# A change to a kernel

A Trainium2 kernel in Tile. Each change is traced through the code before it is run; then its result is given, and at the end why.

## The inputs

From the reference program:

~~~python
D_MODEL = 1024
BATCH = 1
SEQ = 1024
DEPTH = 2
N_META = 16
D_MIX = 1024
FOURIER_HEADS = 4
FOURIER_HEAD_DIM = 64
D_FOURIER = FOURIER_HEADS * FOURIER_HEAD_DIM
POOL_WINDOWS = (2, 4, 8, 16)
N_POOL_GROUPS = 4
POOL_GROUP_DIM = 64
D_POOL = N_POOL_GROUPS * POOL_GROUP_DIM
MLA_HEADS = 4
QK_NOPE_DIM = 128
QK_ROPE_DIM = 64
V_HEAD_DIM = 128
D_ATTN = MLA_HEADS * V_HEAD_DIM
Q_LORA_RANK = 384
KV_LORA_RANK = 256
ROPE_THETA = 10000.0
QUERY_BLOCK = 128
NORM_EPS = 1e-6
IN_SIZES = (D_FOURIER, D_FOURIER, D_POOL, D_POOL, Q_LORA_RANK, KV_LORA_RANK, QK_ROPE_DIM, D_ATTN)
D_IN = 2 * D_FOURIER + 2 * D_POOL + Q_LORA_RANK + KV_LORA_RANK + QK_ROPE_DIM + D_ATTN
DEPTH_2 = 1
PLE_DIM = 256
N_BRANCHES = 4
BRANCH_WIDTH = D_MODEL // 4
HEAD_DIM = 64
N_HEADS = BRANCH_WIDTH // HEAD_DIM
S5_GROUP_CH = 16
S5_GROUPS = BRANCH_WIDTH // S5_GROUP_CH
S5_STATE = 64
RWKV_DECAY_LORA = 64
RWKV_AAA_LORA = 64
RWKV_GATE_LORA = 128
D_FF = 4 * D_MODEL
QBLOCK = 128
LN_EPS = 1e-5
def setup_inputs(seed=0):
    out = dict(first_inputs(seed))
    for name, value in second_inputs(seed + 1).items():
        if name != "x":
            out[name + "_2"] = value
    return out
def setup_inputs(seed=0):
    import zlib
    import numpy as np
    out = dict(_drawn_inputs(seed))
    spreads = {}
    factors = {'q_norm_w': 3.501, 'kv_norm_w': 2.747}
    for name, (base, spread) in spreads.items():
        noise = np.random.default_rng([zlib.crc32(name.encode()), seed]).standard_normal(out[name].shape)
        drawn = base * np.exp(spread * noise) if base else spread * noise
        out[name] = __import__('jax').numpy.asarray(drawn.astype(out[name].dtype))
    for name, factor in factors.items():
        out[name] = (out[name] * factor).astype(out[name].dtype)
    return out
~~~

## The kernel

This version passes the check below. Parts that the changes do not touch are left out, as marked.

~~~python
import math
from contextlib import ExitStack, contextmanager
import numpy as np
import concourse.bacc as bacc
import concourse.bass as bass
import concourse.tile as tile
from concourse import bass_utils, mybir
from concourse.masks import make_identity
from concourse._compat import with_exitstack
F32 = mybir.dt.float32
F32R = mybir.dt.float32r
AF = mybir.ActivationFunctionType
ALU = mybir.AluOpType
AX = mybir.AxisListType
PSUM = bass.MemoryType.PSUM
DRAM = bass.MemoryType.DRAM
P = 128
# ... lines 18 to 23 left out
TCHUNK = [(0, 512), (512, 512)]
KT = 116
# ... lines 26 to 32 stand in the diff
NWEIGHT = 6
NLOAD = 2
class Core:
    def __init__(self, ctx, tc):
        self.tc = tc
        self.nc = tc.nc
        self.pool = ctx.enter_context(tc.tile_pool(name="slots", bufs=NSLOT))
        self.cp = ctx.enter_context(tc.tile_pool(name="consts", bufs=1))
        self.psum = ctx.enter_context(tc.tile_pool(name="banks", bufs=8, space=PSUM))
        self.dr = ctx.enter_context(tc.tile_pool(name="spill", bufs=1, space=DRAM))
        self.n = 0
        self.filler, self.debt = None, 0.0
        nc = self.nc
        self.ident = self.cp.tile([P, P], F32, name="ident")
        make_identity(nc, self.ident)
        self.ones = self.cp.tile([P, P], F32, name="ones")
        nc.vector.memset(self.ones, 1.0)
        self.eps = {}
        for v in (1e-6, 1e-5, 64e-5, 0.0):
            self.eps[v] = self.cp.tile([P, 1], F32, name=self.nm("eps"))
            nc.vector.memset(self.eps[v], v)
    @contextmanager
    def phase(self, name):
        old = self.cp
        with self.tc.tile_pool(name=name, bufs=1) as self.cp:
            yield
        self.cp = old
    def nm(self, s):
        self.n += 1
        return f"{s}_{self.n}"
    def slot(self, s, dt=F32):
        return self.pool.tile([P, W], dt, tag="s", name=self.nm(s), bufs=NSLOT)
    def temp(self, s, dt=F32):
        return self.pool.tile([P, W], dt, tag="t", name=self.nm(s), bufs=NTEMP)
    def side(self, s, dt=F32):
        return self.pool.tile([P, W], dt, tag="l", name=self.nm(s), bufs=NLOAD)
    def bank(self, s):
        return self.psum.tile([P, 512], F32, tag="b", name=self.nm(s), bufs=8)
    def load(self, s, ap):
        t = self.side(s)
        self.nc.sync.dma_start(out=t[:, : ap.shape[-1]], in_=ap)
        return t
    def feed(self, us):
        self.debt += us
        while self.filler is not None and self.debt > 0:
            t = next(self.filler, None)
            if t is None:
                self.filler = None
            else:
# ... lines 82 to 87 stand in the diff
        nc.vector.tensor_tensor(lo, src, hi.bitcast(F32), ALU.subtract)
    def split_new(self, s, src, n, new=None):
        new = new or self.slot
        hi = new(s + "h", F32R)
        lo = new(s + "l", F32R)
        self.split(hi[:, :n], lo[:, :n], src[:, :n])
        return hi, lo
    def weight(self, s, ap):
        part, k, m = ap.shape
        n = k * m
        new = lambda x, dt: self.pool.tile([P, 1040], dt, tag="w", name=self.nm(x), bufs=NWEIGHT)
        raw, hi, lo = new(s, F32), new(s + "h", F32R), new(s + "l", F32R)
        self.nc.sync.dma_start(out=raw[:part, :n].rearrange("p (k m) -> p k m", k=k), in_=ap)
        self.split(hi[:part, :n], lo[:part, :n], raw[:part, :n])
        return (
            hi[:part, :n].rearrange("p (k m) -> p k m", k=k),
            lo[:part, :n].rearrange("p (k m) -> p k m", k=k),
        )
    def mm3(self, out, a, b, start, stop):
        mm = self.nc.tensor.matmul
        mm(out, a[0], b[0], start=start, stop=False)
        mm(out, a[0], b[1], start=False, stop=False)
        mm(out, a[1], b[0], start=False, stop=stop)
    def proj(self, w, x, chunks, evac, off=0):
        wh, wl = w
        for c, (lo, n) in enumerate(chunks):
# ... lines 114 to 131 left out
    def squares(self, tiles, n, off=0):
        nc = self.nc
        acc = None
        for t in tiles:
            sq = self.temp("sq")
# ... lines 137 to 142 left out
    def inv_root(self, dst, acc, n, d, eps, floor=None, heads=None):
        nc = self.nc
        e = 1 if heads is None else 2
        m = P if n % P == 0 else KT
        nt = n // m
        r = self.cp.tile([P, 2 * 9], F32, tag="ir", name=self.nm("ir"), bufs=2)
        ps = self.bank("ms")
        for j in range(nt):
            rhs = self.ones[:, 0:1] if heads is None else heads
            nc.tensor.matmul(ps[:m, j * e : (j + 1) * e], acc[:, j * m : (j + 1) * m], rhs, start=True, stop=True)
        nc.scalar.activation(r[:m, : nt * e], ps[:m, : nt * e], AF.Sqrt, bias=self.eps[eps][:m], scale=1.0 / d)
# ... lines 154 to 167 stand in the diff
    def __init__(self, c, a, l):
        self.c, self.a = c, a
        nc = c.nc
        cs = c.temp("fcs")
        nc.sync.dma_start(out=cs[:, :256], in_=a["fourier_cs"])
        nc.sync.dma_start(out=cs[:, 256:512].rearrange("p (t m) -> p t m", t=2), in_=a["fourier_w"][l])
        self.cw = c.cp.tile([P, 512], F32, name=c.nm("fcw"), tag="fcw")
# ... lines 175 to 203 left out
    def finish(self, gate):
        c, nc, a = self.c, self.c.nc, self.a
        y = [c.temp("fy") for t in range(2)]
        for par in range(2):
# ... lines 208 to 227 left out
            for t in range(2):
# ... lines 229 to 243 left out
                yt = y[t]
# ... lines 245 to 304 left out
        def evac(i, lo, n, ps, g=g, t=t):
# ... lines 306 to 316 left out
class Mla:
    SCALE = (128 + 64) ** -0.5
# ... lines 319 to 345 left out
        scale = self.SCALE
# ... lines 347 to 397 left out
        new = c.slot if h % 2 == 0 else c.side
        kh, kl = new("kh", F32R), new("kl", F32R)
        out[h] = (kh, kl)
        for lo, n in NCHUNK:
# ... lines 402 to 412 left out
        mx = c.cp.tile([P, 8], F32, name=c.nm("mx"), tag="mx", bufs=12)
        parts = []
        for x, (lo, m) in enumerate(NCHUNK):
# ... lines 416 to 435 left out
        gn = sum(n for _, n in grp)
        g0 = grp[0][0]
# ... lines 438 to 440 left out
        ps = c.bank("rb")
        x = 0
        for (_, n), (p, mx) in zip(grp, tiles):
# ... lines 444 to 447 left out
        po = None
        def transposes(b):
            kts = list(range(b * kb, min(9, (b + 1) * kb)))
            if kts[0] % per == 0:
                pts["hl"] = (c.temp("pth", F32R), c.temp("ptl", F32R))
            hi, lo = pts["hl"]
            pt = c.bank("pt")
            x = 0
            for kt in kts:
                for (q0, n), (p, mx) in zip(grp, tiles):
                    nc.tensor.transpose(pt[:KT, x : x + n], p[:n, kt * KT : (kt + 1) * KT], c.ident[:n, :n])
                    x += n
            o = (kts[0] % per) * gn
            c.split(hi[:KT, o : o + x], lo[:KT, o : o + x], pt[:KT, :x])
            for j, kt in enumerate(kts):
                pts[kt] = (hi[:KT, o + j * gn : o + (j + 1) * gn], lo[:KT, o + j * gn : o + (j + 1) * gn])
        def product(b):
            for kt in range(b * kb, min(9, (b + 1) * kb)):
                vh, vl = vt[kt]
                vs = slice((h % 2) * P, (h % 2) * P + P)
                c.mm3(po[:, :gn], (vh[:, vs], vl[:, vs]), pts.pop(kt), kt == 0, kt == 8)
        nb = -(-9 // kb)
# ... lines 470 to 480 left out
    def attend(self, gate, late):
        ks, vts = {}, {0: [], 1: []}
        self.queries()
        for _ in self.keys(0, ks):
            pass
        for _ in self.values(0, vts[0]):
            pass
        lag = 3
        work, waiting = [], []
        slot = 0
        credit = 0.0
        for h in range(4):
            for gi, grp in enumerate(self.groups):
# ... lines 494 to 503 left out
                for q0, n in grp:
                    for _ in self.scores(h, ks[h], q0, n, tiles):
                        slot += 1
                        while waiting and waiting[0][0] <= slot:
                            work.append(waiting.pop(0)[1])
# ... lines 509 to 517 left out
                waiting.append((slot + lag, self.output(h, vts[h // 2], grp, tiles, gate[h])))
# ... lines 519 to 521 left out
        for g in work + [w for _, w in waiting]:
            for _ in g:
                pass
def first_half(c, a, vec, pconst):
# ... lines 526 to 528 left out
    for l in range(2):
# ... lines 530 to 533 left out
        hx = []
# ... lines 535 to 566 left out
        def project(f, silu=False, w=None):
            w = w or c.weight("wi", a["w_in"][l, f])
            t = c.slot("u")
            def evac(i, lo, n, ps):
                nc.vector.tensor_tensor(t[:, lo : lo + n], ps, r[:, lo : lo + n], ALU.mult)
                if silu:
                    nc.scalar.activation(t[:, lo : lo + n], t[:, lo : lo + n], AF.Silu)
            if w in ws:
                return t, evac
            c.proj(w, hx, NCHUNK, evac)
            return t
        at = Mla(c, a, l, last)
# ... lines 579 to 592 left out
        fg = [project(10 + f, True) for f in range(2)]
        py = [pool_prep(c, t, project(2 + t), pconst) for t in range(2)]
# ... lines 595 to 605 left out
        gate = [project(14 + f, True) for f in range(4)]
        del hx
        lo0, n0, chunks = (0, LP, NCHUNK) if not last else (NM, 1024, TCHUNK)
        mx = [None] * 8
# ... lines 610 to 643 left out
    fw = vec[:, 16:24]
# ... lines 645 to 648 left out
def attn_consts(c, a):
    t = c.cp.tile([P, 896], F32R, name="attn_const")
    c.nc.gpsimd.dma_start(out=t, in_=a["attn_const"])
    return {
        "mask_fox": t[:, 0:128],
        "mask_sb": t[:, 128:256],
        "identr": t[:, 256:384],
        "sel": t[:, 384:896],
        "ones": c.ones,
    }
class Heads:
    def __init__(self, c, project, wv, h, fox, consts, f_bias=None):
        self.c, self.fox, self.k = c, fox, consts
# ... lines 662 to 682 left out
        self.project = project
    def pair(self, p):
        c, nc = self.c, self.c.nc
        half = (slice(0, 64), slice(64, 128))
        qs = [c.slot("qa", F32R) for _ in range(2)]
        ks = [c.slot("ka", F32R) for _ in range(2)]
# ... lines 689 to 708 left out
    def forget(self, ff, bias):
# ... lines 710 to 720 left out
        nc.scalar.activation(e, e, AF.Exp, scale=-1.0)
        nc.vector.tensor_scalar(u, e, 1.0, None, ALU.add)
        nc.scalar.activation(l, u, AF.Ln)
        nc.vector.scalar_tensor_tensor(u, u, -1.0, e, ALU.add, ALU.subtract)
        nc.vector.tensor_tensor(l, l, u, ALU.subtract)
        nc.vector.scalar_tensor_tensor(x, x, 0.0, l, ALU.min, ALU.subtract)
        nc.vector.tensor_tensor_scan(e, self.k["ones"][:4, 0:1].to_broadcast([4, n]), x, 0.0, ALU.mult, ALU.add)
        c2 = c.slot("c2", F32R)
        nc.vector.memset(c2[:, :n].bitcast(F32), 0.0)
# ... lines 730 to 742 stand in the diff
            nc.tensor.matmul(o, qa[:, qs], ka[:, ks], start=True, stop=False)
            if lo + m == n:
                mk = self.k["mask_fox" if self.fox else "mask_sb"]
                nc.tensor.matmul(o[:, m - P :], self.k["identr"], mk, start=False, stop=False)
# ... lines 747 to 788 stand in the diff
                pts["hl"] = (c.temp("pth", F32R), c.temp("ptl", F32R))
            hi, lo = pts["hl"]
            pt = c.bank("pt")
            x = 0
# ... lines 793 to 804 stand in the diff
                vs = slice(h * 64, h * 64 + 64)
                ps = po[:64, q0:gn]
# ... lines 807 to 840 stand in the diff
    nc.sync.dma_start(out=t[:, :896], in_=a["rwkv_const"])
    names = ("m_strict", "m_incl", "m_16", "m_32", "bdmask")
    k = {n: t[:, i * P : (i + 1) * P] for i, n in enumerate(names)}
    k.update(bd64=k["bdmask"], eye16=t[:, 640:896])
    return k
class Rwkv:
    DEC = math.exp(-0.5)
    def __init__(self, c, a, project, vec, consts):
        self.c, self.a, self.project, self.vec, self.k = c, a, project, vec, consts
        nc = c.nc
        self.wa2 = c.cp.tile([P, 512], F32, name="wa2")
# ... lines 852 to 859 stand in the diff
        nc.vector.memset(t[:, 0:1], 0.0)
        def evac(i, lo, n, ps):
            nc.scalar.copy(t[:, 1 + lo : 1 + lo + n], ps)
        self.project(f, evac)
        nc.vector.tensor_tensor(d[:, :1024], t[:, 0:1024], t[:, 1:1025], ALU.subtract)
        nc.vector.scalar_tensor_tensor(
            x[:, :1024], d[:, :1024], self.vec["mu"][:, j : j + 1], t[:, 1:1025], ALU.mult, ALU.add
        )
        return x
    def headsum(self, src, evac):
        c, nc = self.c, self.c.nc
        for lo in (0, 512):
            ps = c.bank("hs")
            nc.tensor.matmul(ps, self.k["bd64"], src[:, lo : lo + 512], start=True, stop=True)
            evac(slice(lo, lo + 512), ps)
    def prepare(self, p):
# ... lines 876 to 882 stand in the diff
            ps = c.bank("lw")
            nc.tensor.matmul(ps, self.wa2[0:64, p * P : p * P + P], self.wa[0:64, t], start=True, stop=True)
            nc.scalar.activation(cs[:, t], ps, AF.Sigmoid, bias=col("w0"))
# ... lines 886 to 912 stand in the diff
        self.headsum(pr, lambda t, ps: nc.vector.tensor_tensor(bonus[:, t], ps, v[:, t], ALU.mult))
        bt, kt = c.slot("bt"), c.slot("kt")
        nc.gpsimd.tensor_tensor(al[:, T], al[:, T], kk[:, T], ALU.mult)
        nc.vector.tensor_tensor(bt[:, T], al[:, T], e2[:, T], ALU.mult)
        nc.vector.tensor_tensor(kt[:, T], k[:, T], e2[:, T], ALU.mult)
        ar = [c.slot("ar") for _ in range(2)]
# ... lines 919 to 960 left out
    def half(self, p, i, z, y):
        c, nc, K = self.c, self.c.nc, self.k
        t0 = i * 512
# ... lines 964 to 968 left out
        for rows, uo, ro in ((bt, ut, mr), (kt, ku, kr)):
            for b2 in range(2):
# ... lines 971 to 980 left out
                for e in range(2):
                    v = ps[e].rearrange("p (b j t) -> p b j t", b=2, j=2)
                    for j, (o, mk) in enumerate(((uo, "m_strict"), (ro, "m_incl"))):
                        nc.vector.tensor_tensor(
                            m4(o, P)[:, 2 * b2 : 2 * b2 + 2, e, :],
                            v[:, :, j, :],
# ... lines 987 to 992 stand in the diff
        ch = lambda x: x.rearrange("p (c t) -> p c t", t=64)
        bk = c.temp("bk")
        nc.vector.tensor_tensor(ch(bk[:, 0:512]), ch(bt[:, t0 : t0 + 512]), lam, ALU.mult)
        nc.vector.tensor_tensor(ch(bk[:, 512:1024]), ch(kt[:, t0 : t0 + 512]), lam, ALU.mult)
        rhs = c.temp("rhs")
        def tokens(src, dst):
            ps = c.bank("tt")
# ... lines 1000 to 1011 left out
        ps = c.bank("kv")
# ... lines 1013 to 1017 left out
        for e in range(2):
            nc.scalar.copy(m4(rhs, P)[:, :, e, he[1 - e]], v[:, :, e, :])
        n16, n32, xt, w = c.temp("n16"), c.temp("n32"), c.temp("xt"), c.temp("w")
        q4 = lambda x: x.rearrange("p (m t) -> p m t", m=4)
        def by4(mm, evac):
            for g in range(2):
                ps = c.bank("x")
                for j in range(4):
# ... lines 1026 to 1031 stand in the diff
        mul = lambda x, yy: lambda o, s: nc.tensor.matmul(o, x[:, s], yy[:, s], start=True, stop=True)
# ... lines 1033 to 1038 stand in the diff
        by4(mul(xt, w), lambda t, ps: nc.vector.tensor_tensor(x2[:, t], ps, xd[:, t], ALU.add))
        by4(mul(w, xt), add(xt))
# ... lines 1041 to 1047 left out
        pr, py = c.bank("pr"), c.bank("py")
# ... lines 1049 to 1055 left out
        q = lambda x: x.rearrange("p (b t) -> p b t", b=4)
# ... lines 1057 to 1062 stand in the diff
                for e in range(2):
# ... lines 1064 to 1070 left out
            nc.vector.tensor_tensor(
                q4(gt[:, par * 512 : par * 512 + 512]), q4(ps), K["bdmask"].unsqueeze(1).to_broadcast([P, 4, P]), ALU.mult
# ... lines 1073 to 1078 stand in the diff
                rows = he[par]
                o = ps[he[e], 0:64]
                f = slice(b * P + e * 64, b * P + e * 64 + 64)
                nc.tensor.matmul(
                    o, vb[rows, 512 + f.start : 512 + f.stop], a6[rows, b, e, he[1 - e]], start=True, stop=False
                )
                nc.tensor.matmul(o, kb[rows, f], vb[rows, f], start=False, stop=z is None)
            nz = c.cp.tile([P, 64], F32, name=c.nm("z"), tag="z", bufs=4)
# ... lines 1087 to 1102 left out
        nc.vector.tensor_tensor(y[:, t0 + s : t0 + 512], py[:, s:512], ry[:, 512 + s : 1024], ALU.add)
        return z
    def norm(self, p, y):
        c, nc, vec = self.c, self.c.nc, self.vec
        T = slice(0, 1024)
        col = lambda n: vec[n][:, p : p + 1]
# ... lines 1109 to 1118 stand in the diff
            t = slice(lo, lo + 512)
            ps = c.bank("g2")
# ... lines 1121 to 1129 stand in the diff
                k = 2 * p + i
                self.dgather = c.dr.tile([8, 8, 16, 16], F32, name=f"dg{k}")
                self.dscatter = c.dr.tile([8, 8, 16, 16], F32, name=f"ds{k}")
                z = self.half(p, i, z, y)
            self.norm(p, y)
            out(p, y)
class S5:
    T = 128
# ... lines 1138 to 1146 left out
    def parameters(self):
# ... lines 1148 to 1155 left out
        dt, mag, ang, k, si, co = (next(w) for _ in range(6))
# ... lines 1157 to 1162 left out
        for part in TURN:
# ... lines 1164 to 1166 left out
        nc.scalar.activation(co, ang, AF.Sin, scale=0.5)
        TT(co, co, co, ALU.mult)
        v.tensor_scalar(co, co, -2.0, 1.0, ALU.mult, ALU.add)
        nr, li, den, t1, fre, fim = (next(w) for _ in range(6))
# ... lines 1171 to 1189 left out
        cc = c.slot("s5c")
        nc.scalar.copy(cc[:, 0:256], bc[:, 512:768])
        nc.scalar.activation(cc[:, 256:512], bc[:, 768:1024], AF.Copy, scale=-1.0)
        self.cc = cc
# ... lines 1194 to 1202 left out
        self.bz = [c.slot("s5z") for _ in range(2)]
        ps = c.bank("s5t")
        for x in range(4):
            nc.tensor.transpose(ps[:, x * P : (x + 1) * P], bb[:, x * P : (x + 1) * P], c.ident)
        for r in range(2):
            g.memset(self.bz[r][:, :1024], 0.0)
            for s in range(2):
                for j in range(4):
                    rows = slice(32 * j, 32 * j + 32)
# ... lines 1212 to 1214 left out
        T = self.T
# ... lines 1216 to 1218 left out
        C, S, M, X = tv(cosT), tv(sinT), tv(magT), tv(tm)
# ... lines 1220 to 1222 left out
        while n < T:
            b = lambda x: x[:, :, n - 1 : n].to_broadcast([P, 8, n])
            lo, hi, th = slice(0, n), slice(n, 2 * n), slice(0, n)
            TT(C[:, :, hi], C[:, :, lo], b(C), ALU.mult)
            TT(X[:, :, th], S[:, :, lo], b(S), ALU.mult)
            TT(C[:, :, hi], C[:, :, hi], X[:, :, th], ALU.subtract)
            TT(S[:, :, hi], S[:, :, lo], b(C), ALU.mult)
            TT(X[:, :, th], C[:, :, lo], b(S), ALU.mult)
            TT(S[:, :, hi], S[:, :, hi], X[:, :, th], ALU.add)
            n *= 2
# ... lines 1233 to 1300 stand in the diff
            nc.scalar.activation(y[s][:, :1024], y[s][:, :1024], AF.Gelu_apprx_tanh)
        yx = [c.split_new("yg", y[s], 1024, c.temp) for s in range(2)]
        for s in range(2):
            w = c.weight("glu", self.a["s5_glu"][s])
            sg = c.temp("sg")
            def evac(i, lo, n, ps):
                t = slice(lo, lo + n)
# ... lines 1308 to 1313 stand in the diff
    hx = [c.split_new("x", x2[k], 1024) for k in range(8)]
    del x2[:]
# ... lines 1316 to 1352 stand in the diff
        for p in range(2):
# ... lines 1354 to 1360 stand in the diff
            t = merged[f] if first else c.slot("mt")
# ... lines 1362 to 1364 left out
            c.proj(c.weight("wb", a["w_branch"][n, f]), yx, TCHUNK, evac)
            if not first:
                nc.gpsimd.tensor_tensor(merged[f][:, T], merged[f][:, T], t[:, T], ALU.add)
    mx = []
# ... lines 1369 to 1385 left out
    hx = []
# ... lines 1387 to 1435 left out
def layer_norm(c, ts, g, b):
    nc = c.nc
    for lo in (0, 512):
        t = slice(lo, lo + 512)
        ps = c.bank("lm")
# ... lines 1441 to 1443 left out
        for f in range(8):
            nc.vector.scalar_tensor_tensor(ts[f][:, t], ps, -1.0 / 1024, ts[f][:, t], ALU.mult, ALU.add)
            sq = c.temp("lsq")
# ... lines 1447 to 1475 left out
def first_constants():
# ... lines 1477 to 1486 left out
    hi, lo = _round12(tab)
# ... lines 1488 to 1491 left out
    cs = np.zeros((P, 256))
# ... lines 1493 to 1538 left out
    st = lambda f: np.stack([f(l) for l in range(2)])
# ... lines 1540 to 1556 left out
    fox = np.where(i[None, :] <= i[:, None], 0.0, -1e30)
# ... lines 1558 to 1563 left out
    same = lambda n: s // n == t // n
    rwkv = [
        same(64) & (s < t),
        same(64) & (s <= t),
        same(32) & (s // 16 > t // 16),
        same(64) & (s // 32 > t // 32),
        same(64),
# ... lines 1571 to 1619 left out
    bias = np.zeros((P, 1), w["fox_f_bias"].dtype)
# ... lines 1621 to 1623 left out
        "w_in_2": _wtiles(w["w_in"], [ar(s, s + P) for s in starts]),
        "w_fv": _vtiles(w["w_in"][:, 768:1028]),
        "w_sv": _vtiles(w["w_in"][:, 2564:2820]),
# ... lines 1627 to 1639 left out
    t = c.cp.tile([P, sum(VEC2_COLS) + 1], F32, name="vec2")
    c.nc.sync.dma_start(out=t, in_=ap)
    vec, x = {}, 0
    for (n, _), w in zip(VEC2, VEC2_COLS):
# ... lines 1644 to 1657 left out
    vec2 = load_vec2(c, a["vec2"])
# ... lines 1659 to 1665 left out
def kernel(**inputs):
# ... lines 1667 to 1671 left out
    for name in IN_NAMES:
        v = np.ascontiguousarray(host[name])
        arrays[f"in_{name}_dram"] = v
        args.append(nc.dram_tensor(f"in_{name}_dram", v.shape, mybir.dt.from_np(v.dtype), kind="ExternalInput").ap())
    args.append(nc.dram_tensor("out_0_dram", (8, P, 1024), F32, kind="ExternalOutput").ap())
# ... lines 1677 to 1681 left out
~~~

## The check

Each version is built for the chip and then run in the instruction-level simulator with its race detector on. The run must end, and the outputs must be finite and agree with the reference within bounds. A version can fail by a data race, a semaphore race, a deadlock, NaN or inf, wrong values, a read of memory that it has not written, or a refusal by the build. The simulator fills memory that was never written with NaN and refuses most reads of bytes that still belong to an earlier tile. Tile gives a tile its slot at its first write; tiles of one tag take their slots in the order in which the code first writes them, while other ready work may be reordered; a deadlock over slots is found when the kernel is built.

## Change 1, to the kernel above

~~~diff
--- before.py
+++ after.py
@@ -26,7 +26,6 @@
 TURN = (6.28125, 0.001934051513671875, 1.2556659146094242e-06)
 PI_BELOW = 3.1415925
 ALPHA = 2.0**0.25
-SPILLED = (0, 2)
 MLP_CHUNKS = (6, 6, 5, 5, 5, 5)
 NSLOT = 29
 NTEMP = 11
@@ -82,6 +81,8 @@
                 self.debt -= t
         if self.filler is None:
             self.debt = 0.0
+    def drain(self):
+        self.feed(1e9)
     def split(self, hi, lo, src):
         nc = self.nc
         nc.scalar.copy(hi, src)
@@ -154,14 +155,17 @@
         if floor is not None:
             nc.vector.tensor_scalar(r[:m, : nt * e], r[:m, : nt * e], floor, None, ALU.max)
         nc.vector.reciprocal(r[:m, : nt * e], r[:m, : nt * e])
+        if heads is not None:
+            nc.vector.tensor_copy(
+                dst[:, :n].rearrange("p (j e) -> p j e", e=64), r[:, : 2 * nt].unsqueeze(2).to_broadcast([P, 2 * nt, 64])
+            )
         per = 512 // m
         for j0 in range(0, nt, per):
             ps = self.bank("mb")
             k = min(per, nt - j0)
             for j in range(j0, j0 + k):
                 o = ps[:, (j - j0) * m : (j - j0 + 1) * m]
-                col = r[:m, j * e : (j + 1) * e]
-                lhs = col.to_broadcast([m, P]) if e == 1 else col.unsqueeze(2).to_broadcast([m, 2, 64])
+                lhs = r[:m, j : j + 1].to_broadcast([m, P]) if heads is None else dst[:, j * P : (j + 1) * P]
                 nc.tensor.matmul(o, lhs, self.ident[:m, :m], start=True, stop=True)
             nc.scalar.copy(dst[:, j0 * m : j0 * m + k * m], ps[:, : k * m])
 class Fourier:
@@ -730,13 +734,15 @@
         nc.scalar.copy(c2[0:4, :n], e)
         nc.vector.tensor_tensor(c2[32:36, :n], e, c2[0:4, :n].bitcast(F32), ALU.subtract)
         self.c2 = c2
-    def scores(self, qk, h, i):
+    def scores(self, qk, h, i, tiles):
         c, nc = self.c, self.c.nc
         (qa, me), (ka, kl) = qk
         qs = slice(i * P, (i + 1) * P)
         n = (i + 1) * P
         parts = []
-        for lo in range(0, n, 512):
+        if self.fox:
+            mx = c.cp.tile([P, 6], F32, name=c.nm("mx"), tag="mx", bufs=8)
+        for x, lo in enumerate(range(0, n, 512)):
             m = min(512, n - lo)
             ks = slice(lo, lo + m)
             o = c.bank("sc")[:, :m]
@@ -747,42 +753,43 @@
             if self.fox:
                 nc.tensor.matmul(o, self.k["sel"][:, h * P : (h + 1) * P], self.c2[:, ks], start=False, stop=False)
             nc.tensor.matmul(o, qa[me, qs], kl[me, ks], start=False, stop=True)
-            parts.append((lo, m, o))
-        return parts, n
-    def weights(self, qk, h, i):
+            parts.append((ks, o))
+            if self.fox:
+                nc.vector.tensor_reduce(mx[:, x : x + 1], o, AX.X, ALU.max, negate=True)
+            if lo + m == n:
+                p = c.temp("p")
+                if self.fox:
+                    self.exponentials(p, parts, mx)
+                    tiles.append((i, p, mx))
+                else:
+                    self.sticks(p, parts, n)
+                    tiles.append((i, p, None))
+            yield m * (3 if self.fox else 2) * 0.42e-3
+    def exponentials(self, p, parts, mx):
+        nc = self.c.nc
+        if len(parts) == 2:
+            nc.vector.tensor_tensor(mx[:, 0:1], mx[:, 0:1], mx[:, 1:2], ALU.min)
+        for x, (ks, o) in enumerate(parts):
+            nc.scalar.activation(p[:, ks], o, AF.Exp, bias=mx[:, 0:1], accum_out=mx[:, 2 + x : 3 + x])
+        if len(parts) == 2:
+            nc.vector.tensor_tensor(mx[:, 2:3], mx[:, 2:3], mx[:, 3:4], ALU.add)
+        nc.vector.reciprocal(mx[:, 4:5], mx[:, 2:3])
+    def sticks(self, p, parts, n):
         c, nc = self.c, self.c.nc
-        parts, n = self.scores(qk, h, i)
-        p = c.temp("p")
-        if self.fox:
-            mx = c.cp.tile([P, 6], F32, name=c.nm("mx"), tag="mx", bufs=8)
-            for x, (lo, m, ps) in enumerate(parts):
-                nc.vector.tensor_reduce(mx[:, x : x + 1], ps, AX.X, ALU.max, negate=True)
-            if len(parts) == 2:
-                nc.vector.tensor_tensor(mx[:, 0:1], mx[:, 0:1], mx[:, 1:2], ALU.min)
-            for x, (lo, m, ps) in enumerate(parts):
-                nc.scalar.activation(
-                    p[:, lo : lo + m], ps, AF.Exp, bias=mx[:, 0:1], accum_out=mx[:, 2 + x : 3 + x]
-                )
-            if len(parts) == 2:
-                nc.vector.tensor_tensor(mx[:, 2:3], mx[:, 2:3], mx[:, 3:4], ALU.add)
-            nc.vector.reciprocal(mx[:, 4:5], mx[:, 2:3])
-            nc.vector.tensor_scalar(p[:, :n], p[:, :n], mx[:, 4:5], None, ALU.mult)
-        else:
-            r = c.temp("rest")
-            for lo, m, ps in parts:
-                nc.scalar.activation(r[:, 1 + lo : 1 + lo + m], ps, AF.Sigmoid, scale=-1.0)
-                nc.scalar.activation(p[:, lo : lo + m], ps, AF.Sigmoid)
-            nc.vector.memset(r[:, n + 1 : n + 2], 1.0)
-            nc.vector.tensor_tensor_scan(
-                r[:, n:0:-1], r[:, n:0:-1], self.k["ones"][:, 0:1].to_broadcast([P, n]), 1.0, ALU.mult, ALU.mult
-            )
-            nc.gpsimd.tensor_tensor(p[:, :n], p[:, :n], r[:, 2 : n + 2], ALU.mult)
-        return p
-    def output(self, h, tiles, ptiles, y):
+        r = c.temp("rest")
+        for ks, o in parts:
+            nc.scalar.activation(r[:, 1 + ks.start : 1 + ks.stop], o, AF.Sigmoid, scale=-1.0)
+            nc.scalar.activation(p[:, ks], o, AF.Sigmoid)
+        nc.vector.memset(r[:, n + 1 : n + 2], 1.0)
+        nc.vector.tensor_tensor_scan(
+            r[:, n:0:-1], r[:, n:0:-1], self.k["ones"][:, 0:1].to_broadcast([P, n]), 1.0, ALU.mult, ALU.mult
+        )
+        nc.gpsimd.tensor_tensor(p[:, :n], p[:, :n], r[:, 2 : n + 2], ALU.mult)
+    def output(self, h, group, y):
         c, nc = self.c, self.c.nc
+        tiles = [i for i, _, _ in group]
         g0, gn = tiles[0], len(tiles) * P
         nk = tiles[-1] + 1
-        po = c.bank("po")
         pts = {}
         def transposes(b):
             if b % 2 == 0:
@@ -793,12 +800,13 @@
             o = (b % 2) * 512
             for kt in range(2 * b, min(nk, 2 * b + 2)):
                 x0 = x
-                for i, p in zip(tiles, ptiles):
+                for i, p, _ in group:
                     if kt <= i:
                         nc.tensor.transpose(pt[:, x : x + P], p[:, kt * P : (kt + 1) * P], c.ident)
                         x += P
                 pts[kt] = (hi[:, o + x0 : o + x], lo[:, o + x0 : o + x], gn - (x - x0))
             c.split(hi[:, o : o + x], lo[:, o : o + x], pt[:, :x])
+            return x / P * 0.107
         def product(b):
             for kt in range(2 * b, min(nk, 2 * b + 2)):
                 (ph, pl, q0), (vh, vl) = pts.pop(kt), self.v[kt]
@@ -807,34 +815,60 @@
                 nc.tensor.matmul(ps, vh[:, vs], ph, start=(kt == 0), stop=False)
                 nc.tensor.matmul(ps, vl[:, vs], ph, start=False, stop=False)
                 nc.tensor.matmul(ps, vh[:, vs], pl, start=False, stop=(kt == nk - 1))
+            return 6 * gn * 0.42e-3
         nb = -(-nk // 2)
         d = 2
+        yt = y[h // 2][(h % 2) * 64 : (h % 2) * 64 + 64, g0 * P : g0 * P + gn]
+        po = None
         for b in range(nb + d):
+            t = 0.0
             if b < nb:
-                transposes(b)
+                t += transposes(b)
+            if b == min(1, nb - 1) and self.fox:
+                rb = c.bank("rb")
+                for x, (_, _, mx) in enumerate(group):
+                    nc.tensor.matmul(
+                        rb[:64, x * P : x * P + P], mx[:, 4:5].to_broadcast([P, 64]), c.ident, start=True, stop=True
+                    )
+                nc.scalar.copy(yt, rb[:64, :gn])
+                t += 0.107 * len(group)
             if b >= d:
-                product(b - d)
-            yield
-        nc.scalar.copy(y[h // 2][(h % 2) * 64 : (h % 2) * 64 + 64, g0 * P : g0 * P + gn], po[:64, :gn])
-        yield
-    def attend(self, y):
-        pending, left = None, 0
+                if po is None:
+                    po = c.bank("po")
+                t += product(b - d)
+            if b == nb + d - 1:
+                if self.fox:
+                    nc.vector.tensor_tensor(yt, po[:64, :gn], yt, ALU.mult)
+                else:
+                    nc.scalar.copy(yt, po[:64, :gn])
+            yield t
+    def attend(self, y, idle):
+        c = self.c
+        work, clock, credit = [], 0.0, 0.0
+        def spend(t):
+            nonlocal clock, credit
+            clock += t
+            c.feed(t * idle)
+            credit = min(credit + t * 1.1, 3.0)
+            while work and work[0][0] <= clock and credit > 0:
+                u = next(work[0][1], None)
+                if u is None:
+                    work.pop(0)
+                else:
+                    clock += u
+                    credit -= u
         for h in range(4):
             if h % 2 == 0:
                 qk = self.pair(h // 2)
-            for tiles in ((6, 7), (4, 5), (2, 3), (0, 1)):
-                ptiles = []
-                for j, i in enumerate(tiles):
-                    ptiles.append(self.weights(qk[h % 2], h, i))
-                    if pending is not None:
-                        share = -(-left // (len(tiles) - j))
-                        for _ in range(share):
-                            next(pending, None)
-                        left -= share
-                pending = self.output(h, tiles, ptiles, y)
-                left = tiles[-1] // 2 + 1 + 3
-        for _ in pending:
-            pass
+            for g in ((6, 7), (4, 5), (2, 3), (0, 1)):
+                tiles = []
+                for i in g:
+                    for t in self.scores(qk[h % 2], h, i, tiles):
+                        spend(t)
+                work.append((clock + 2.0, self.output(h, tiles, y)))
+        for _, g in work:
+            for t in g:
+                c.feed(t * idle)
 def rwkv_consts(c, a):
     nc = c.nc
     t = c.slot("rwkv_const")
@@ -852,8 +886,6 @@
         nc.sync.dma_start(out=self.wa2, in_=a["rwkv_lora"])
         self.wa = self.shifted(12, 6, c.slot)
         nc.scalar.activation(self.wa[0:64, :1024], self.wa[0:64, :1024], AF.Tanh)
-        self.g1 = self.shifted(13, 7, c.slot)
-        nc.scalar.activation(self.g1[:, :1024], self.g1[:, :1024], AF.Sigmoid)
     def shifted(self, f, j, new):
         c, nc = self.c, self.c.nc
         t, d, x = c.temp("rp"), c.temp("rd"), new("rx")
@@ -876,7 +908,7 @@
         c, nc, vec = self.c, self.c.nc, self.vec
         col = lambda n: vec[n][:, p : p + 1]
         T = slice(0, 1024)
-        r, k, v = self.shifted(6 + p, p, c.temp), self.shifted(8 + p, 2 + p, c.temp), self.shifted(10 + p, 4 + p, c.slot)
+        k = self.shifted(8 + p, 2 + p, c.temp)
         cs, al = c.temp("cs"), c.temp("al")
         for lo in (0, 512):
             t = slice(lo, lo + 512)
@@ -886,27 +918,23 @@
             ps = c.bank("la")
             nc.tensor.matmul(ps, self.wa2[64:128, p * P : p * P + P], self.wa[64:128, t], start=True, stop=True)
             nc.scalar.activation(al[:, t], ps, AF.Sigmoid, bias=col("a0"))
-        mask = c.temp("mask")
-        nc.gpsimd.memset(mask[:, T], 1.0)
-        nc.gpsimd.memset(mask[:, 0:1024:64], 0.0)
-        nc.vector.tensor_tensor_scan(cs[:, T], mask[:, T], cs[:, T], 0.0, ALU.mult, ALU.add)
+        sq, rn = c.temp("sq"), c.temp("rn")
+        nc.scalar.activation(sq[:, T], k[:, T], AF.Square, scale=col("k_k"))
+        r = self.shifted(6 + p, p, c.temp)
+        c.inv_root(rn, sq, 1024, 1, 0.0, 1e-12, self.heads)
+        nc.vector.tensor_tensor_scan(cs[:, T], self.mask[:, T], cs[:, T], 0.0, ALU.mult, ALU.add)
         e1, e2 = c.temp("e1"), c.temp("e2")
         nc.vector.memset(e1[:, 0:1], 1.0)
         nc.scalar.activation(e1[:, 1:1025], cs[:, T], AF.Exp, scale=-self.DEC)
         nc.scalar.activation(e2[:, T], cs[:, T], AF.Exp, scale=self.DEC)
         self.lam = c.cp.tile([P, 16], F32, name=c.nm("lam"), tag="lam", bufs=2)
         nc.vector.tensor_copy(self.lam, e1[:, 64:1025:64])
-        sq = cs
-        nc.scalar.activation(sq[:, T], k[:, T], AF.Square, scale=col("k_k"))
-        rn = c.temp("rn")
-        self.headsum(sq, lambda t, ps: nc.scalar.activation(rn[:, t], ps, AF.Sqrt))
-        nc.vector.tensor_scalar(rn[:, T], rn[:, T], 1e-12, None, ALU.max)
-        nc.vector.reciprocal(rn[:, T], rn[:, T])
-        kk = c.temp("kk")
+        kk = sq
         nc.vector.scalar_tensor_tensor(kk[:, T], k[:, T], col("k_k"), rn[:, T], ALU.mult, ALU.mult)
         u = rn
-        nc.gpsimd.tensor_scalar(u[:, T], al[:, T], -1.0, col("k_a"), ALU.add, ALU.mult)
+        nc.vector.tensor_scalar(u[:, T], al[:, T], -1.0, col("k_a"), ALU.add, ALU.mult)
         nc.vector.scalar_tensor_tensor(k[:, T], u[:, T], 1.0, k[:, T], ALU.add, ALU.mult)
+        v = self.shifted(10 + p, 4 + p, c.slot)
         pr = u
         nc.vector.scalar_tensor_tensor(pr[:, T], r[:, T], col("r_k"), k[:, T], ALU.mult, ALU.mult)
         bonus = c.slot("bonus")
@@ -987,6 +1015,7 @@
                             K[mk].unsqueeze(1).to_broadcast([P, 2, P]),
                             ALU.mult,
                         )
+        c.feed(2)
         xd = self.block_inverse(ut)
         vb, kb = c.slot("vb"), c.temp("kb")
         lam = self.lam[:, 8 * i : 8 * i + 8].unsqueeze(2).to_broadcast([P, 8, 64])
@@ -1026,6 +1055,7 @@
                     m = 4 * g + j
                     mm(ps[:, j * P : (j + 1) * P], slice(m * P, (m + 1) * P))
                 evac(slice(g * 512, g * 512 + 512), ps)
+            c.feed(1)
         def lower(t, ps):
             for o, mk in ((n16, "m_16"), (n32, "m_32")):
                 nc.vector.tensor_tensor(q4(o[:, t]), q4(ps), K[mk].unsqueeze(1).to_broadcast([P, 4, P]), ALU.mult)
@@ -1033,6 +1063,7 @@
         add = lambda x: lambda t, ps: nc.vector.tensor_tensor(x[:, t], ps, x[:, t], ALU.add)
         cpy = lambda x: lambda t, ps: nc.scalar.copy(x[:, t], ps)
         by4(lambda o, s: nc.tensor.transpose(o, ut[:, s], c.ident), lower)
+        c.feed(22)
         by4(lambda o, s: nc.tensor.transpose(o, xd[:, s], c.ident), cpy(xt))
         by4(mul(n16, xd), cpy(w))
         x2 = c.temp("x2")
@@ -1057,6 +1088,7 @@
         nc.vector.tensor_tensor(q(ry[:, 0:512]), q(pr), a4[:, :, 1, :], ALU.add)
         nc.scalar.copy(ry[:, 512:1024], py)
         gt = c.slot("gt")
+        c.feed(1)
         for par in range(2):
             ps = c.bank("g")
             for b in range(4):
@@ -1073,6 +1105,7 @@
             )
         py = c.bank("py")
         for j in range(8):
+            c.feed(0.7)
             b, par = j // 2, j % 2
             ps = c.bank("z")
             for e in range(2):
@@ -1109,10 +1142,9 @@
         m, sq = c.temp("gm"), c.temp("gs")
         self.headsum(y, lambda t, ps: nc.vector.scalar_tensor_tensor(y[:, t], ps, -1.0 / 64, y[:, t], ALU.mult, ALU.add))
         nc.scalar.activation(sq[:, T], y[:, T], AF.Square)
-        self.headsum(
-            sq, lambda t, ps: nc.scalar.activation(m[:, t], ps, AF.Sqrt, bias=c.eps[64e-5], scale=1.0 / 64)
-        )
-        nc.vector.reciprocal(m[:, T], m[:, T])
+        c.feed(2)
+        c.inv_root(m, sq, 1024, 64, 64e-5, heads=self.heads)
+        c.feed(1)
         nc.vector.scalar_tensor_tensor(y[:, T], y[:, T], col("lnx_g"), m[:, T], ALU.mult, ALU.mult)
         nc.vector.scalar_tensor_tensor(y[:, T], y[:, T], col("lnx_b"), self.bonus[:, T], ALU.add, ALU.add)
         for lo in (0, 512):
@@ -1121,9 +1153,19 @@
             nc.tensor.matmul(ps, self.wa2[:, 256 + p * P : 256 + (p + 1) * P], self.g1[:, t], start=True, stop=True)
             nc.vector.tensor_tensor(y[:, t], ps, y[:, t], ALU.mult)
     def run(self, out):
-        c = self.c
+        c, nc = self.c, self.c.nc
+        self.heads = c.cp.tile([P, 2], F32, name="heads")
+        nc.vector.memset(self.heads, 0.0)
+        for e in range(2):
+            nc.vector.memset(self.heads[e * 64 : e * 64 + 64, e : e + 1], 1.0)
+        self.mask = c.temp("mask")
+        nc.vector.memset(self.mask[:, :1024], 1.0)
+        nc.vector.memset(self.mask[:, 0:1024:64], 0.0)
         for p in range(2):
             self.prepare(p)
+            if p == 0:
+                self.g1 = self.shifted(13, 7, c.slot)
+                nc.scalar.activation(self.g1[:, :1024], self.g1[:, :1024], AF.Sigmoid)
             y = c.slot("yr")
             z = None
             for i in range(2):
@@ -1233,68 +1275,85 @@
         v.tensor_copy(M, mag.unsqueeze(2).to_broadcast([P, 8, T]))
         v.memset(M[:, :, 0], 0.0)
         self.C, self.S, self.M, self.mag = cosT, sinT, magT, mag
-    def run(self, y, dcol):
+    def chain(self, s, y, dcol):
         c, nc = self.c, self.c.nc
         v, g = nc.vector, nc.gpsimd
         T = self.T
-        carry = [None, None]
-        for k in range(1024 // T):
-            for s in range(2):
-                tok = slice(k * T, (k + 1) * T)
-                half = slice(s * 512, s * 512 + 512)
-                C, S = self.C[:, half], self.S[:, half]
-                bu = [c.bank("bu") for _ in range(2)]
-                for r in range(2):
-                    for j in range(4):
-                        nc.tensor.matmul(
-                            bu[r][:, j * T : (j + 1) * T],
-                            self.bz[r][:, (4 * s + j) * P : (4 * s + j + 1) * P],
-                            self.u[s][:, tok],
-                            start=True,
-                            stop=True,
-                        )
-                w, t = c.temp("sw"), c.temp("st")
-                re, im, t0, t1 = w[:, :512], w[:, 512:1024], t[:, :512], t[:, 512:1024]
-                v.tensor_tensor(re, bu[0], C, ALU.mult)
-                v.tensor_tensor(t0, bu[1], S, ALU.mult)
-                g.tensor_tensor(re, re, t0, ALU.add)
-                v.tensor_tensor(im, bu[1], C, ALU.mult)
-                v.tensor_tensor(t1, bu[0], S, ALU.mult)
-                g.tensor_tensor(im, im, t1, ALU.subtract)
-                if carry[s] is not None:
-                    for x, cr in ((re, carry[s][:, 0:4]), (im, carry[s][:, 4:8])):
-                        v.tensor_tensor(x[:, 0:512:T], x[:, 0:512:T], cr, ALU.add)
-                for x in (re, im):
-                    v.tensor_tensor_scan(x, self.M[:, half], x, 0.0, ALU.mult, ALU.add)
-                xs, t = c.temp("sx"), c.temp("st")
-                xr, xi, t0, t1 = xs[:, :512], xs[:, 512:1024], t[:, :512], t[:, 512:1024]
-                v.tensor_tensor(xr, re, C, ALU.mult)
-                g.tensor_tensor(t0, im, S, ALU.mult)
-                v.tensor_tensor(xr, xr, t0, ALU.subtract)
-                g.tensor_tensor(xi, im, C, ALU.mult)
-                v.tensor_tensor(t1, re, S, ALU.mult)
-                v.tensor_tensor(xi, xi, t1, ALU.add)
-                if k + 1 < 1024 // T:
-                    nc_ = c.cp.tile([P, 8], F32, name=c.nm("scar"), tag="scar", bufs=4)
-                    m = self.mag[:, 4 * s : 4 * s + 4]
-                    v.tensor_tensor(nc_[:, 0:4], xr[:, T - 1 : 512 : T], m, ALU.mult)
-                    v.tensor_tensor(nc_[:, 4:8], xi[:, T - 1 : 512 : T], m, ALU.mult)
-                    carry[s] = nc_
-                ps = c.bank("sy")
+        half = slice(s * 512, s * 512 + 512)
+        C, S = self.C[:, half], self.S[:, half]
+        carry = None
+        def inputs(k):
+            bu = [c.bank("bu") for _ in range(2)]
+            for r in range(2):
                 for j in range(4):
-                    rows = slice(32 * j, 32 * j + 32)
-                    col = slice((4 * s + j) * 32, (4 * s + j) * 32 + 32)
-                    f = slice(j * T, (j + 1) * T)
-                    nc.tensor.matmul(ps[rows, :T], self.cc[:, col], xr[:, f], start=True, stop=False, tile_position=(0, 32 * j))
                     nc.tensor.matmul(
-                        ps[rows, :T],
-                        self.cc[:, 256 + col.start : 256 + col.stop],
-                        xi[:, f],
-                        start=False,
+                        bu[r][:, j * T : (j + 1) * T],
+                        self.bz[r][:, (4 * s + j) * P : (4 * s + j + 1) * P],
+                        self.u[s][:, k * T : (k + 1) * T],
+                        start=True,
                         stop=True,
-                        tile_position=(0, 32 * j),
                     )
-                v.scalar_tensor_tensor(y[s][:, tok], self.u[s][:, tok], dcol[:, s : s + 1], ps[:, :T], ALU.mult, ALU.add)
+            return bu
+        n = 1024 // T
+        bu = inputs(0)
+        yield
+        for k in range(n):
+            tok = slice(k * T, (k + 1) * T)
+            w, t = c.temp("sw"), c.temp("st")
+            re, im, t0, t1 = w[:, :512], w[:, 512:1024], t[:, :512], t[:, 512:1024]
+            v.tensor_tensor(re, bu[0], C, ALU.mult)
+            v.tensor_tensor(t0, bu[1], S, ALU.mult)
+            g.tensor_tensor(re, re, t0, ALU.add)
+            v.tensor_tensor(im, bu[1], C, ALU.mult)
+            v.tensor_tensor(t1, bu[0], S, ALU.mult)
+            g.tensor_tensor(im, im, t1, ALU.subtract)
+            yield
+            if k + 1 < n:
+                bu = inputs(k + 1)
+            for i, x in enumerate((re, im)):
+                if carry is not None:
+                    v.tensor_tensor(x[:, 0:512:T], x[:, 0:512:T], carry[:, 4 * i : 4 * i + 4], ALU.add)
+                v.tensor_tensor_scan(x, self.M[:, half], x, 0.0, ALU.mult, ALU.add)
+            yield
+            xs, t = c.temp("sx"), c.temp("st")
+            xr, xi, t0, t1 = xs[:, :512], xs[:, 512:1024], t[:, :512], t[:, 512:1024]
+            g.tensor_tensor(t0, im, S, ALU.mult)
+            v.tensor_tensor(xr, re, C, ALU.mult)
+            g.tensor_tensor(xi, im, C, ALU.mult)
+            v.tensor_tensor(t1, re, S, ALU.mult)
+            yield
+            v.tensor_tensor(xr, xr, t0, ALU.subtract)
+            v.tensor_tensor(xi, xi, t1, ALU.add)
+            if k + 1 < n:
+                carry = c.cp.tile([P, 8], F32, name=c.nm("scar"), tag="scar", bufs=4)
+                m = self.mag[:, 4 * s : 4 * s + 4]
+                v.tensor_tensor(carry[:, 0:4], xr[:, T - 1 : 512 : T], m, ALU.mult)
+                v.tensor_tensor(carry[:, 4:8], xi[:, T - 1 : 512 : T], m, ALU.mult)
+            ps = c.bank("sy")
+            for j in range(4):
+                rows = slice(32 * j, 32 * j + 32)
+                col = slice((4 * s + j) * 32, (4 * s + j) * 32 + 32)
+                f = slice(j * T, (j + 1) * T)
+                nc.tensor.matmul(ps[rows, :T], self.cc[:, col], xr[:, f], start=True, stop=False, tile_position=(0, 32 * j))
+                nc.tensor.matmul(
+                    ps[rows, :T],
+                    self.cc[:, 256 + col.start : 256 + col.stop],
+                    xi[:, f],
+                    start=False,
+                    stop=True,
+                    tile_position=(0, 32 * j),
+                )
+            v.scalar_tensor_tensor(y[s][:, tok], self.u[s][:, tok], dcol[:, s : s + 1], ps[:, :T], ALU.mult, ALU.add)
+            yield
+    def run(self, y, dcol):
+        chains = [self.chain(s, y, dcol) for s in range(2)]
+        for _ in range(3):
+            next(chains[0])
+        while chains:
+            for g in list(chains):
+                if next(g, 0) == 0:
+                    chains.remove(g)
+                self.c.feed(1.1)
     def gate(self, y, bcol):
         c, nc = self.c, self.c.nc
         for s in range(2):
@@ -1308,6 +1367,33 @@
                 nc.scalar.activation(sg[:, t], ps, AF.Sigmoid, bias=bcol[:, s : s + 1])
             c.proj(w, yx, TCHUNK, evac)
             nc.vector.tensor_tensor(y[s][:, :1024], y[s][:, :1024], sg[:, :1024], ALU.mult)
+def gate_filler(c, a, hx, gd, pool):
+    nc = c.nc
+    def weight(u):
+        raw = pool.tile([P, 512], F32, tag="fr", name=c.nm("fr"), bufs=2)
+        t = c.side("fw", F32R)
+        nc.sync.dma_start(
+            out=raw.rearrange("p (k m) -> p k m", k=4), in_=a["w_in_2"][18 + u // 2][:, 4 * (u % 2) : 4 * (u % 2) + 4, :]
+        )
+        c.split(t[:, 0:512], t[:, 512:1024], raw)
+        return t
+    w = weight(0)
+    for f in range(32):
+        ps = [c.bank("fg") for _ in TCHUNK]
+        for part in range(2):
+            now = w
+            if (f, part) != (31, 1):
+                w = weight(2 * f + part + 1)
+            for o, (lo, n) in zip(ps, TCHUNK):
+                for j in range(4):
+                    k = 4 * part + j
+                    wh, wl = now[:, j * P : (j + 1) * P], now[:, 512 + j * P : 512 + (j + 1) * P]
+                    c.mm3(o, (wh, wl), [x[:, lo : lo + n] for x in hx[k]], k == 0, k == 7)
+                    yield 0.65
+        for o, (lo, n) in zip(ps, TCHUNK):
+            s = pool.tile([P, 512], F32, tag="fg", name=c.nm("fg"), bufs=1)
+            nc.scalar.activation(s, o, AF.Sigmoid)
+            nc.sync.dma_start(out=gd[f // 8, f % 8][:, lo : lo + n], in_=s)
 def second_half(c, a, x2, vec2, out):
     nc = c.nc
     T = slice(0, 1024)
@@ -1316,37 +1402,32 @@
     def project(f, evac):
         c.proj(c.weight("w2", a["w_in_2"][f]), hx, TCHUNK, evac)
     yd = c.dr.tile([4, 2, P, 1024], F32, name="branches")
-    gd = c.dr.tile([2, 8, P, 1024], F32, name="gates")
+    gd = c.dr.tile([4, 8, P, 1024], F32, name="gates")
     def keep(n):
         def put(p, y):
             nc.sync.dma_start(out=yd[n, p], in_=y[:, T])
         return put
-    def gate(n, f, new):
-        s = new("gate")
-        project(18 + 8 * n + f, lambda i, lo, m, ps: nc.scalar.activation(s[:, lo : lo + m], ps, AF.Sigmoid))
-        return s
-    with c.phase("rwkv"):
-        Rwkv(c, a, project, vec2, rwkv_consts(c, a)).run(keep(2))
-    with c.phase("s5"):
-        y = [c.slot("ys") for _ in range(2)]
-        s5 = S5(c, a, project, None)
-        s5.run(y, vec2["s5_d"])
-        s5.gate(y, vec2["s5_b"])
-        for p in range(2):
-            keep(0)(p, y[p])
-        del s5, y
-    for i, n in enumerate(SPILLED):
-        for f in range(8):
-            s = gate(n, f, c.temp)
-            nc.sync.dma_start(out=gd[i, f], in_=s[:, T])
-    with c.phase("heads"):
-        k = attn_consts(c, a)
-        for n, fox in ((1, True), (3, False)):
-            y = [c.slot("yh") for _ in range(2)]
-            Heads(c, project, a["w_fv" if fox else "w_sv"], hx, fox, k, vec2["fox"]).attend(y)
+    with c.phase("branches"):
+        c.filler = gate_filler(c, a, hx, gd, c.cp)
+        with c.phase("rwkv"):
+            Rwkv(c, a, project, vec2, rwkv_consts(c, a)).run(keep(2))
+        with c.phase("s5"):
+            y = [c.slot("ys") for _ in range(2)]
+            s5 = S5(c, a, project, None)
+            s5.run(y, vec2["s5_d"])
+            s5.gate(y, vec2["s5_b"])
             for p in range(2):
-                keep(n)(p, y[p])
-            del y
+                keep(0)(p, y[p])
+            del s5, y
+        with c.phase("heads"):
+            k = attn_consts(c, a)
+            for n, fox in ((1, True), (3, False)):
+                y = [c.slot("yh") for _ in range(2)]
+                Heads(c, project, a["w_fv" if fox else "w_sv"], hx, fox, k, vec2["fox"]).attend(y, 0.7)
+                for p in range(2):
+                    keep(n)(p, y[p])
+                del y
+        c.drain()
     merged = [None] * 8
     for n in (0, 2, 1, 3):
         yx = []
@@ -1354,7 +1435,7 @@
             t = c.load("yb", yd[n, p])
             yx.append(c.split_new("yb", t, 1024))
         for f in range(8):
-            s = c.load("gs", gd[SPILLED.index(n), f]) if n in SPILLED else gate(n, f, c.slot)
+            s = c.load("gs", gd[n, f])
             first = merged[f] is None
             if first:
                 merged[f] = c.temp("mg")
~~~

### Trace

1. The diff, in order.
 - `SPILLED` goes, and `drain` is added.
 - `inv_root` with `heads` expands `r` into `dst` and uses `dst` as the stationary operand.
 - `Heads.scores` becomes a generator (tag "b" banks, tag "t" `p`, tag "mx" with 8 buffers). `output` gains an `rb` bank and delays `po`. `attend` gets a work queue driven by `clock` and `credit`.
 - Rwkv: `g1` moves into `run`, `mask` becomes one long-lived temp, `prepare` is reordered and feeds are added.
 - S5 runs as two generator chains.
 - `gate_filler` uses two "fg" banks, tag "l" tiles and pool tags "fr" and "fg". `gd` grows to four branches.

2. `inv_root` with heads: n=1024, so m=128 and nt=8. `ps` column 2j+e holds head e for the tokens of block j. `r[:, :16]` broadcasts to [128,16,64], filling `dst[:, :1024]`. Block j is then [token, channel], and its product with `ident` is [channel, token]. Does the copy overwrite a block still to be read? For j0=0, blocks 0..3 are read and then written; for j0=4, blocks 4..7. All 1024 columns are written before the first read. PSUM is read by ScalarE and written by TensorE, which the Trainium skill's PSUM page permits. Closed.

3. Rwkv temps: is 11 enough with `mask` held? At `e1, e2` the live ones are mask, k, cs, al, sq, rn, r, e1, e2, which is nine. At `v`, cs is dead, so eight plus `rp` and `rd` make ten. `rn` is fully written by `inv_root` before `kk` reads it. `g1` is written after `prepare(0)` and is first read in `norm`. The swap of `u` to VectorE is an ordinary SBUF operation. Closed on the printed lines; the left-out ones in `half` are not judged.

4. S5: each chain has at most sw, st, sx, st, so eight temps for two chains. Banks: two `bu` per chain and a transient `sy`, plus two held by the filler, fit in eight. `inputs(k+1)` comes after all reads of the old `bu`. At k=0 `carry` is None; at k=7 no carry is made. Closed.

5. Filler: `now` and the prefetched `w` are the two "l" tiles. At f=0, part=1, the third `weight` takes the slot of the part 0 tile, whose matmuls precede it. At f=31, part=1, no load follows. Each bank has one accumulation group, started at k=0 and stopped at k=7. `gd[n, f]` is written for all 32 gates, and `c.drain()` precedes the reads. Whether a left-out line uses `side` inside the phase cannot be seen.

6. `attend`: does the queue keep up with the scores? A fox group yields `m * 3 * 0.42e-3` per chunk.
 - Group (6,7) covers 896+1024=1920 columns, so 2.42. A head has 36 blocks, 4608 columns, 5.81. Credit earned is at most 5.81*1.1=6.39 per head.
 - Output of (6,7): transposes 15*0.107=1.61, `rb` 0.214, four products at 6*256*0.42e-3=0.645, so 4.40. The others are 3.33, 2.25 and 1.18. One head costs 11.16.
 Output therefore costs 11.16 against 6.39 of credit, and nothing in `spend` bounds the length of `work`. `while work and work[0][0] <= clock and credit > 0` stops as soon as credit is spent.

7. First trips by hand, fox, G0..G3 being head 0.
 - After (6,7): clock 2.42, G0 ready at 4.42. During (4,5) credit is capped at 3.0.
 - At tile 2 the clock passes 4.42 and G0 runs b0 to b3, credit -0.11. G0 ends during tile 0, credit about -0.5.
 - Head 0 ends with G1, G2, G3 untouched: six `p` temps.
 - Middle trip: running on, head 1 ends with G4..G7 untouched, eight `p` temps, credit about -0.5.
 - In head 2, G4 takes `pth, ptl` (10) and tile 6 of G8 takes `p` (11). G4 b2 then asks for a second `pth, ptl` pair.
 The "t" tag has 11 slots, and all are taken here.

8. Could reordering rescue this point? G4 `product(0)` and `product(1)` need only the first pair and `po`, and can free two slots. The transposes of b2 and b3 can go into banks early and free G4's `p` tiles. So this point alone is not a proven deadlock. Likewise `mx` (8 buffers, G4..G7 holding 8): the ninth can get a slot if G4's `rb` matmul goes ahead of it.

9. Last trip, head 3. Credit earned in four heads is at most 25.6, less about 1.6 lost to the 3.0 cap, so about 24. Two heads of output cost 22.3, leaving about 1.6 for head 2. Code order at the end of head 3 is therefore: G0..G7 done, G8 through about b1, G9..G15 untouched. That is 16 `p` tiles and G8's pair, 18 tiles of tag "t", written in code order before any later `pth` is allocated.
 Eleven slots must carry them. A `p` is released only by its last `nc.tensor.transpose(...)`, and in code all those from G8 b2 on come after the late `p` tiles. `c.split(hi...)` for b2 needs a fresh `pth`, ordered after all 16 `p`.

10. Can unsplit transposes into PSUM break the cycle? Reaching 11 needs seven slots: G8's pair (2), G8's `p` (2), G9's (2) and G10's (2). Their transposes need b2, b3 of G8, three `pt` for G9 and two for G10: seven banks never emptied, since emptying needs the withheld `pth`. The filler holds two of the eight, `po` one more. The blocked `p` tiles' `sc` banks, first written earlier in tag order, are also held because `exponentials` cannot write `p`. The banks run out, so the cycle stands: late `p` waits for an old `p`, the old `p` for transposes, the transposes for banks, the banks for a `pth` queued behind the late `p`.
 The `mx` tag tightens it: 14 live tiles against 8 buffers.

11. The non-fox call: scores cost less (3.87 per head) and output about 10.3, so the backlog is worse.

12. Weighing: layouts, indices and the drained gates close. The unbounded queue over 11 temps and 8 banks does not, and it is independent of data. Forecast: the build finds a slot deadlock in `Heads.attend`, before any value is computed.

Verdict before the run: it deadlocks (chance of passing: 10 in 100).

### Result

The version deadlocked.

~~~text
DeadlockException: Deadlock detected!
Tile w2l_2797_17902 (needed by I-17905, InstTensorTensor from kernel.py::89) is waiting for a slot of tag 'w' of pool 'slots' (bufs=6); all of that tag's slots are held by sbvh_2773_17664, sbvh_2776_17670, sbvl_2774_17665, sbvl_2777_17671, w2_2795_17900, w2h_2796_17901.
Tile mx_2625_16889 (needed by I-16894, InstTensorReduce from kernel.py::758) is waiting for a slot of tag 'mx' of pool 'heads' (bufs=8); all of that tag's slots are held by mx_2556_16513, mx_2563_16550, mx_2570_16588, mx_2579_16621, mx_2586_16643, mx_2589_16653, mx_2608_16811, mx_2617_16852.
Tile fw_2738_17464 (needed by I-17466, InstTensorCopy from kernel.py::88) is waiting for a slot of tag 'l' of pool 'slots' (bufs=2); all of that tag's slots are held by fw_2658_17044, fw_2711_17314.
Tile rb_2644_16998 (needed by I-16999, InstMatmult from kernel.py::830) is waiting for a slot of tag 'b' of pool 'banks' (bufs=8); all of that tag's slots are held by pt_2639_16971, pt_2643_16991, sc_2626_16890, sc_2628_16910, sc_2631_16923, sc_2632_16937, sc_2635_16957, sc_2641_16979.
Tile fr_2843_18205 (needed by I-18207, InstDMACopy from kernel.py::1375) is waiting for a slot of tag 'fr' of pool 'branches' (bufs=2); all of that tag's slots are held by fr_2737_17463, fr_2760_17598.
If the tiles on a line above must be live at the same time, raise bufs= for their tag or give some of them another tag.
  line 1758, in kernel: with tile.TileContext(nc) as tc:
~~~

## Trying a fix

Steps 6 and 8 found it: the unbounded `work` queue. `mx_2625_16889` is the ninth `mx` on 8 buffers; `rb_2644_16998`, which would free some, gets no bank behind six `sc` and two `pt`. The repair must bound the queue in `attend`, where outputs are deferred.

~~~diff
--- before.py
+++ after.py
@@ -866,4 +866,8 @@
                     for t in self.scores(qk[h % 2], h, i, tiles):
                         spend(t)
+                while work:
+                    for t in work.pop(0)[1]:
+                        clock += t
+                        c.feed(t * idle)
                 work.append((clock + 2.0, self.output(h, tiles, y)))
         for _, g in work:
~~~

One output at most now waits while a group is scored. In code order that is four `mx` of 8; four `p`, one `rest` and two `pth`/`ptl` pairs, nine of 11 temps; and two `fg`, one `po`, two `sc` and one `pt` or `rb`, six of 8 banks. `pair` again starts with only two `p` held. The waits on tags `w`, `l` and `fr` should follow the same cycle. The remaining risk is left-out lines, and values or races that the deadlock hid. Chance of passing: 77 in 100.

The patched version passed the check.

The run confirms that emptying `work` before each append lets the version build and pass; it was not run on a chip. The patch cures the fault and gives up the interleave: in code order each output now stands whole between two groups' scores, since scoring a group passes the 2.0 wait only at the last chunk of a fox group (6,7). "Steps 6 and 8 found it" overstates step 8, which named `mx` but held that "the ninth can get a slot". The passing patch does not show "must bound the queue". No further place shows.

## Why change 1 failed

The deciding rule, that tiles of one tag are first written in code order, is the check's; it keeps the bank that would free an old `mx` behind the scores' own banks. The old kernel had the same `bufs=8`, but read each `mx` for the last time inside `weights`, when it scaled `p`, and kept one `pending` output, which `share` used up during the next group.

On a chip. The build stops while the instructions are being ordered, so no program exists and nothing reaches a chip.

The trace in hindsight. Steps 6 and 7 decided it: the recounted costs stand, and the unbounded `work` list is the root. The chain named was only partly the one reported. Step 8 held at its own point but was not carried on to the next groups: counting the names in code order, the eight `mx` held are those of G5 to G8, so G4's were freed, and `mx_2625_16889` is G9's first. The `rb` tile that waits is G5's, and it comes after the listed `sc` tiles in tag `b`, with no bank left. The two `pt` are G5's own, and they cannot be emptied because their `pth` follows G9's `p` in tag `t`. Step 9's "about 1.6 lost to the 3.0 cap" should be about 2.1, because the 0.53 earned at tile 2 is lost as well; G8 would still stop near b1. Step 10 is false for the reported stop: "The filler holds two of the eight, `po` one more"; the holders are six `sc` and two `pt`. Its "seven slots" are also listed as eight. Step 12 blames "11 temps"; the message lists no wait on tag `t`, and names `mx`, which step 8 set aside and step 10 took only as tightening. Step 11's non-fox backlog is bounded by the same loop in the patched version. Steps 3 and 5 left unprinted lines open.

To carry over. When a fixed interleave becomes a queue paced by credit, compare credit earned with work cost per round, then multiply the backlog by every tile each entry keeps alive, small statistics tiles included. Before letting a release run early, check that its own bank is not queued behind the blocked tiles.
